# A change to a kernel

A Trainium2 kernel in raw Bass for eight cores. Each change is traced through the code before it is run; then its result is given, and at the end why.

## The inputs

From the reference program:

~~~python
D_MODEL = 1024
BATCH = 4
SEQ = 8192
DEPTH = 1
ATT_HEADS = 8
ATT_KV_HEADS = 2
ATT_HEAD_DIM = 64
WINDOW = 128
ATT_BLOCK = 128
RET_HEADS = 4
RET_QK_DIM = 64
RET_V_DIM = 128
RET_CHUNK = 128
ROT_BASE = 10000.0
ATT_WIDTH = ATT_HEADS * ATT_HEAD_DIM
ATT_KV_WIDTH = ATT_KV_HEADS * ATT_HEAD_DIM
RET_QK_WIDTH = RET_HEADS * RET_QK_DIM
RET_WIDTH = RET_HEADS * RET_V_DIM
MIX_WIDTH = ATT_WIDTH + RET_WIDTH
IN_SPLITS = (ATT_WIDTH, ATT_KV_WIDTH, ATT_KV_WIDTH, ATT_WIDTH,
             RET_QK_WIDTH, RET_QK_WIDTH, RET_WIDTH, RET_WIDTH)
IN_WIDTH = sum(IN_SPLITS)
RMS_EPS = 1e-6
GN_EPS = 1e-6
NEG_INF = -1e30
kernel_name = "hymba_swa_sink_retention_hybrid"
def setup_inputs(seed: int = 0) -> dict:
    key = jax.random.key(seed)
    ks = jax.random.split(key, 8)
    x = jax.random.normal(ks[0], (BATCH, SEQ, D_MODEL), jnp.float32)
    norm_g = 1.0 + 0.02 * jax.random.normal(ks[1], (DEPTH, D_MODEL), jnp.float32)
    w_in = jax.random.normal(ks[2], (DEPTH, D_MODEL, IN_WIDTH), jnp.float32) * D_MODEL ** -0.5
    att_sinks = 0.5 * jax.random.normal(ks[3], (DEPTH, ATT_HEADS), jnp.float32)
    ret_gn_g = 1.0 + 0.02 * jax.random.normal(ks[4], (DEPTH, RET_WIDTH), jnp.float32)
    w_out = jax.random.normal(ks[5], (DEPTH, MIX_WIDTH, D_MODEL), jnp.float32) * MIX_WIDTH ** -0.5
    final_g = 1.0 + 0.02 * jax.random.normal(ks[6], (D_MODEL,), jnp.float32)
    return {"x": x, "norm_g": norm_g, "w_in": w_in, "att_sinks": att_sinks,
            "ret_gn_g": ret_gn_g, "w_out": w_out, "final_g": final_g}
~~~

## The kernel

This version passes the check below. Parts that the changes do not touch are left out, as marked.

~~~python
import math
from contextlib import ExitStack
import numpy as np
import ml_dtypes
import concourse.bass as bass
import concourse.mybir as mybir
from concourse.bass_utils import run_bass_kernel_spmd
F32 = mybir.dt.float32
BF16 = mybir.dt.bfloat16
AF = mybir.ActivationFunctionType
ALU = mybir.AluOpType
AX = mybir.AxisListType
D = 1024
NCORES = 8
SEQ = 8192
HALF = SEQ // 2
CH = 128
RMS_EPS = 1e-6
GN_EPS = 1e-6
NEG = -30000.0
ATT_SCALE = 64 ** -0.5
A_RV, A_AK, A_AV, A_AQ = 0, 512, 640, 768
B_AZ, B_RZ, B_RQ, B_RK = 0, 512, 1024, 1280
WA = 1280
WB = 1536
WP = 1280
NX = 7
NTB = 5
NST = 3
NKV = 4
LAG = 2
PIECES = [(0, 0), (1, 0), (0, 1), (2, 0), (3, 0), (1, 1), (4, 0), (5, 0), (2, 1), (6, 0), (7, 0), (3, 1), (4, 1), (5, 1),
          (6, 1), (7, 1)]
NHD = 3
DE = D + 8
SEMS = (
# ... lines 37 to 49 left out
    def __init__(self, e):
        self.e = e
        self.level = {}
    def wait_ge(self, sem, n):
        if n > self.level.get(sem.name, 0):
            self.e.wait_ge(sem, n)
            self.level[sem.name] = n
def build_program(NP, NM):
    NT = NP + NM
    nc = bass.Bass("TRN2", target_bir_lowering=False)
    es = ExitStack()
    def dram(name, shape, dt, kind="ExternalInput"):
        return nc.dram_tensor(name, list(shape), dt, kind=kind).ap()
# ... lines 63 to 80 left out
    def sb(name, shape, dt):
        return es.enter_context(nc.sbuf_tensor(name, list(shape), dt))
    def slots(name, n, shape, dt):
        return [sb(f"{name}{i}", shape, dt) for i in range(n)]
# ... lines 85 to 118 left out
    rotw = sb("rotw0", [128, 512], F32)
    qkp = slots("qkp", 2, [128, 512], BF16)
    qT = slots("qT", 2, [128, 2, 128], BF16)
    kTp = slots("kTp", 2, [128, 2, 2, 128], BF16)
    rv = slots("rv", 3, [128, 512], BF16)
    gate_all = sb("gate", [128, 2048], F32)
    gate = [gate_all[:, i * 1024:(i + 1) * 1024] for i in range(2)]
    dkt = sb("dkt", [128, NP * 4], F32)
    dkr = sb("dkr", [128, 4 * 8], F32)
    ssq = sb("ssq", [128, 8], F32)
    rr = sb("rr", [128, 8], F32)
    PT = [[sb(f"PT{i}_{u}", [128, 1024], BF16) for u in range(2)] for i in range(2)]
    qk_pre = [PT[1][i // 2][:, (i % 2) * 512:(i % 2 + 1) * 512] for i in range(4)]
    sqq = sb("sqq0", [128, 512], BF16)
    sqk = sb("sqk0", [128, 128], BF16)
    Mq = slots("Mq", 2, [128, 2], F32)
    Mk = slots("Mk", 3, [128, 2], F32)
    tmpc = slots("tmpc", 2, [128, 8], F32)
    negC = slots("negC", 2, [128, 2], F32)
    osq = sb("osq0", [128, 4, 132], F32)
    esk = slots("esk", 2, [128, 8], F32)
    scD = slots("scD", 2, [128, 512], BF16)
    Sst = sb("Sst", [128, 2, 128], F32)
    Sdec = sb("Sdec", [128, 2, 128], F32)
    Sbf = slots("Sbfp", 2, [128, 2, 2, 128], BF16)
    den = slots("den", 2, [128, 16], F32)
    gns = slots("gns", 2, [128, 12], F32)
    gg = sb("gg0", [128, 512], F32)
    mix = slots("mix", 2, [128, D], BF16)
    mixT = slots("mixT", 2, [128, D], BF16)
    yy = slots("yy", 2, [128, DE], F32)
    stat2 = slots("stat2", 2, [128, 4], F32)
    ring = PT[0] + [mixT[0]] + hm + mix + [mixT[1]]
    NHS = len(ring)
    ring = [ring[(i - NP) % NHS] for i in range(NHS)]
    Gbf, GT = yy[0][:, 0:D].bitcast(BF16), yy[1][:, 0:D].bitcast(BF16)
    def hh(c):
        return ring[c % NHS]
    def r_col(c):
        return rst[:, c % 8:c % 8 + 1]
    ps = es.enter_context(nc.psum_tensor("ps", [128, 8 * 512], F32))
    bank = [ps[:, i * 512:(i + 1) * 512] for i in range(8)]
    RING = (0, 1, 2, 7)
    def ring_bank(k):
        return bank[RING[k % 4]]
    def pairs(m):
        return (3, 5) if m % 2 == 0 else (5, 3)
    def two(b):
        return ps[:, b * 512:(b + 2) * 512]
    s = {n: es.enter_context(nc.semaphore(n)) for n in SEMS}
    block = es.enter_context(nc.Block())
    def tbx(c):
        return (4, 0, 1, 2, 3)[(c - NP) % NTB]
    def hte_dve(c):
        return c < 6 or c % 3 != 2
    def n_hte(c, dve):
        return sum(1 for i in range(c + 1) if hte_dve(i) == dve)
    def piece_after(c):
        return 2 + (c - 5) // 5 * 2 + (c % 5 == 3) if c >= 5 and c % 5 in (1, 3) else None
    def piece_of(n):
        return PIECES[n - 2]
    def piece_at(i):
        return piece_after(i + LAG) if i + LAG < NP + 2 else None
    def values_at(i):
        n = piece_at(i)
        return piece_of(n)[0] if n is not None and piece_of(n)[1] == 0 else None
    def wait_rows(w, c):
        w.wait_ge(s["hh_d"], min(c + 1, NHD))
        if c >= NHD:
            w.wait_ge(s["hh_p"], c + 1 - NHD)
    def w_piece(n):
        return wstage[n % NST], s[f"ws{n % NST}"], 16 * (n // NST + 1)
    def sp_program(e):
        w = Passed(e)
        def load_x(c):
            if c >= NX:
                if c - NX < NP:
                    wait_rows(w, c - NX)
                    w.wait_ge(s["sqx"], c - NX + 1)
                else:
                    w.wait_ge(s["yy1"], c - NX - NP + 1)
            e.dma_start(out=xs[c % NX][:, 0:D], in_=x_d[c * CH:(c + 1) * CH, :]).then_inc(s[f"xl{c % NX}"], 16)
        def load_w(n):
            st, q, _ = w_piece(n)
            if n >= NST:
                free_stage(n - NST)
            if n < 2:
                e.dma_start(out=st[:, 0:1024], in_=wk_d[:, n * 1024:(n + 1) * 1024]).then_inc(q, 16)
            elif n < 18:
                kb, part = piece_of(n)
                e.dma_start(out=st[:, :], in_=wr_d[kb * 128:(kb + 1) * 128, part * WP:(part + 1) * WP]).then_inc(q, 16)
            else:
                kb = n - 18
                e.dma_start(out=st[:, 0:D], in_=wo_d[kb * 128:(kb + 1) * 128, :]).then_inc(q, 16)
        def free_stage(n):
            if n < 2:
                w.wait_ge(s["wk"], 4 * (n + 1))
            elif n < 18:
                kb, part = piece_of(n)
                if part == 0:
                    w.wait_ge(s["wv"], kb + 1)
                    w.wait_ge(s["wa"], kb + 1)
                else:
                    w.wait_ge(s["wb"], kb + 1)
            else:
                w.wait_ge(s["wo"], n - 18 + 1)
        def load_tb(c):
            if c < NP + NTB:
                if c > NP:
                    w.wait_ge(s["rotw"], NP // 2 - 4 + c - NP)
            else:
                w.wait_ge(s["rotw"], NP // 2 + c - NTB - NP + 1)
            e.dma_start(out=tb[tbx(c)], in_=tab_d[(c - NP) * CH:(c - NP + 1) * CH, :]).then_inc(s[f"tl{tbx(c)}"], 16)
        def load_cs(i):
            e.dma_start(out=gate_all[:, i * 512:(i + 1) * 512], in_=cs_d[:, i * 512:(i + 1) * 512]).then_inc(s[f"cs{i}"], 16)
        def load_xT(c):
            m = c - NP
            if m >= 2:
                w.wait_ge(s["hTc"], m - 1)
            elif m == 1:
                w.wait_ge(s["g"], NP - NHS + 1 + max(i for i in range(NHS) if ring[(NP - NHS + i) % NHS] in hm))
            e.dma_start(out=xT[m % 2], in_=xT_d[m * CH:(m + 1) * CH, :]).then_inc(s[f"xt{m % 2}"], 16)
        def store_r(c):
            n = c - NP + 1
            w.wait_ge(s["rstd"], n + 1)
            e.dma_start(out=r_d[n:n + 1, :].rearrange("o t -> t o"), in_=r_col(c)).then_inc(s[f"rs{n % 2}"], 16)
        def load_r(c):
            n = c - NP + 1
            w.wait_ge(s[f"rs{n % 2}"], 16 * (n // 2 + 1))
            if n >= 3:
                w.wait_ge(s["kT"], (n - 2))
            e.dma_start(out=Rb[n % 3][:, :], in_=r_d[n:n + 1, :].partition_broadcast(128)).then_inc(s[f"rl{n % 3}"], 16)
        load_x(0)
        e.dma_start(out=ident_bf[:, :], in_=idb_d[:, :]).then_inc(s["ident"], 16)
        e.dma_start(out=g_col[:, :], in_=g_d[:, :]).then_inc(s["gcol"], 16)
        load_w(0)
        load_w(1)
        load_x(1)
        e.dma_start(out=dkt[:, :], in_=dk_d[:, :]).then_inc(s["dkt"], 16)
        load_cs(0)
        for c in range(2, NP + 2):
            load_x(c)
            if piece_after(c) is not None:
                load_w(piece_after(c))
            if c in (7, 14, 21):
                load_cs(c // 7)
            if c == 10:
                e.dma_start(out=gn_col[:, 0:4], in_=gn_d[:, :]).then_inc(s["late0"], 16)
                e.dma_start(out=sinks[:, :], in_=snk_d[:, :]).then_inc(s["late1"], 16)
            if c == NP - 3:
                load_xT(NP)
        store_r(NP - 1)
        load_r(NP - 1)
        store_r(NP)
        load_r(NP)
        load_w(14)
        load_tb(NP)
        load_w(15)
        load_xT(NP + 1)
        load_w(16)
        store_r(NP + 1)
        load_w(17)
        for i, (t, d) in ((2, (cdtab, cd_d)), (3, (masks, msk_d)), (4, (causal, cz_d))):
            e.dma_start(out=t[:, :], in_=d[:, :]).then_inc(s[f"late{i}"], 16)
        load_r(NP + 1)
        load_x(NP + 2)
        load_tb(NP + 1)
        load_xT(NP + 2)
        load_w(18)
        load_x(NP + 3)
        load_tb(NP + 2)
        load_w(19)
        e.dma_start(out=fg_rep[:, :], in_=fg_d[:, :]).then_inc(s["late5"], 16)
        store_r(NP + 2)
        load_r(NP + 2)
        for n in range(20, 26):
            load_w(n)
        def store(m):
            w.wait_ge(s["fin"], m + 1)
            e.dma_start(out=out_d[m * CH:(m + 1) * CH, :], in_=yy[m % 2][:, 0:D]).then_inc(s[f"st{m % 2}"], 16)
        for t in range(NM):
            if t + 4 < NM:
                load_x(NP + t + 4)
            if t + 3 < NM:
                load_xT(NP + t + 3)
                load_tb(NP + t + 3)
                store_r(NP + t + 3)
            if t >= 3:
                store(t - 3)
            if t + 3 < NM:
                load_r(NP + t + 3)
        store(NM - 3)
        store(NM - 2)
        for h in range(2):
            w.wait_ge(s["fin"], NM + h)
            e.dma_start(out=out_d[(NM - 1) * CH:NM * CH, h * 512:(h + 1) * 512],
                        in_=yy[(NM - 1) % 2][:, h * 512:(h + 1) * 512]).then_inc(s[f"sl{h}"], 16)
        n0 = (NM - 1 + 1) // 2
        e.wait_ge(s["st0"], 16 * n0)
        e.wait_ge(s["st1"], 16 * (NM - 1 - n0))
        e.wait_ge(s["sl0"], 16)
        e.wait_ge(s["sl1"], 16)
    def pe_program(e):
        w = Passed(e)
        def rows_of(c):
            if c < NP:
                w.wait_ge(s["hTe_d"], n_hte(c, True))
                w.wait_ge(s["hTe_a"], n_hte(c, False))
            else:
                w.wait_ge(s["hTc"], c - NP + 1)
        def by_token(out, W, w0, n, c):
            for kb in range(8):
                last = e.matmul(out, lhsT=hT[c % 2][:, kb * 128:(kb + 1) * 128], rhs=W[:, kb, w0:w0 + n],
                                start=(kb == 0), stop=(kb == 7))
            return last
        def by_feature(out, W, w0, c):
            for kb in range(8):
                last = e.matmul(out, lhsT=W[:, kb, w0:w0 + 128], rhs=hT[c % 2][:, kb * 128:(kb + 1) * 128],
                                start=(kb == 0), stop=(kb == 7))
            return last
        def transposes(c):
            wait_rows(w, c)
            if c >= 2:
                w.wait_ge(s["hTe_d"], n_hte(c - 2, True))
                w.wait_ge(s["hTe_a"], n_hte(c - 2, False))
            if c == 0:
                w.wait_ge(s["ident"], 16)
            pb = bank[c % 2].bitcast(BF16)
            for kb in range(8):
                last = e.transpose(pb[:, kb * 128:(kb + 1) * 128], hh(c)[:, kb * 128:(kb + 1) * 128], ident_bf[:])
            last.then_inc(s["tp"], 1)
        def prefix_keys(c):
            b = bank[RING[2 + (c // 2) % 2]]
            rows_of(c)
            if c == 0:
                w.wait_ge(s["wk"], 8)
            if c % 2 == 0 and c >= 4:
                w.wait_ge(s["rotw"], c // 2 - 1)
            by_token(b[:, (c % 2) * 256:(c % 2 + 1) * 256], Wb, B_RK, 256, c).then_inc(s["kp"], 1)
        def prefix_state(c):
            w.wait_ge(s["qkb"], c // 2 + 1)
            for j in range(2):
                for half in range(2):
                    last = e.matmul(bank[3 + j * 2 + half],
                                    lhsT=qk_pre[(c // 2) % 4][:, (c % 2) * 256 + j * 128:(c % 2) * 256 + (j + 1) * 128],
                                    rhs=hh(c)[:, half * 512:(half + 1) * 512], start=(c == 0), stop=(c == NP - 1))
            last.then_inc(s["g"], 1)
        def key_value(c, b, done):
            by_feature(b[:, 0:128], Wa, A_AK, c)
            by_token(b[:, 128:256], Wa, A_AV, 128, c).then_inc(done, 1)
        for i in range(NP):
            if i >= 5:
                prefix_state(i - 5)
            transposes(i)
            if i >= 1:
                prefix_keys(i - 1)
        prefix_state(NP - 5)
        prefix_keys(NP - 1)
        w.wait_ge(s["wa"], 8)
        w.wait_ge(s["rotw"], NP // 2 - 1)
        key_value(NP - 1, bank[2], s["akav_p"])
        prefix_state(NP - 4)
        def project(j):
            c = NP + j
            b = ring_bank(0)
            rows_of(c)
            if j >= 1:
                w.wait_ge(s["grz"], j)
            else:
                w.wait_ge(s["hTe_d"], n_hte(NP - 2, True))
                w.wait_ge(s["hTe_a"], n_hte(NP - 2, False))
            for q in range(4):
                last = by_feature(b[:, q * 128:(q + 1) * 128], Wa, A_AQ + q * 128, c)
            last.then_inc(s["aq"], 1)
            if j == 0:
                w.wait_ge(s["sqk"], 1)
                w.wait_ge(s["rotw"], NP // 2)
                e.matmul(bank[7][:, 0:128], lhsT=ones_bf[:], rhs=sqk[:], start=True, stop=True).then_inc(s["nkp"], 1)
            else:
                w.wait_ge(s["qkTe"], 3 * j)
            key_value(c, ring_bank(1), s["akav"])
            if j > 0:
                queries_keys(j)
            if j == 0:
                w.wait_ge(s["Mk"], 1)
                w.wait_ge(s["wv"], 8)
            elif j <= 3:
                w.wait_ge(s["gaz"], j)
            else:
                w.wait_ge(s["yy1"], j - 3)
            by_token(ring_bank(3), Wa, A_RV, 512, c).then_inc(s["rvp"], 1)
            w.wait_ge(s["sqq"], j + 1)
            e.matmul(ring_bank(4)[:, 0:512], lhsT=ones_bf[:], rhs=sqq[:], start=True, stop=True).then_inc(s["nq"], 1)
            w.wait_ge(s["va"], j + 2)
            w.wait_ge(s["sqk"], j + 2)
            e.matmul(ring_bank(5)[:, 0:128], lhsT=ones_bf[:], rhs=sqk[:], start=True, stop=True).then_inc(s["nk"], 1)
        def queries_keys(j):
            if j == 0:
                w.wait_ge(s["kT"], 1)
                w.wait_ge(s["va"], 1)
                w.wait_ge(s["wb"], 8)
            elif j <= 2:
                w.wait_ge(s["rotw"], NP // 2 + j)
            elif j == 3:
                w.wait_ge(s["mixTe"], 1)
            else:
                w.wait_ge(s["yy0"], j - 3)
            by_token(ring_bank(2), Wb, B_RQ, 512, NP + j).then_inc(s["rqrk"], 1)
        def gates(j):
            c = NP + j
            w.wait_ge(s["rv"], j + 1)
            by_token(ring_bank(7), Wb, B_AZ, 512, c).then_inc(s["az"], 1)
            w.wait_ge(s["Mq"], j + 1)
            by_token(ring_bank(8), Wb, B_RZ, 512, c).then_inc(s["rz"], 1)
        def mix_transposes(m, b):
            w.wait_ge(s["mixr"], m + 1)
            w.wait_ge(s["rotw"], NP // 2 + min(m + 3, NM))
            if m == NM - 2:
                w.wait_ge(s["yy0"], m - 1)
            pb = b.bitcast(BF16)
            for kb in range(8):
                last = e.transpose(pb[:, kb * 128:(kb + 1) * 128], mix[m % 2][:, kb * 128:(kb + 1) * 128], ident_bf[:])
            last.then_inc(s["mt"], 1)
        def last_transposes(part, b):
            if part == 0:
                w.wait_ge(s["mixa"], NM)
                w.wait_ge(s["exp0"], NM)
            else:
                w.wait_ge(s["mixr"], NM)
                w.wait_ge(s["yy1"], NM - 2)
            pb = b.bitcast(BF16)
            for kb in range(4 * part, 4 * part + 4):
                last = e.transpose(pb[:, kb * 128:(kb + 1) * 128], mix[(NM - 1) % 2][:, kb * 128:(kb + 1) * 128], ident_bf[:])
            last.then_inc(s["mt"], 1)
        def query_key_transposes(j):
            p = ring_bank(9).bitcast(BF16)
            w.wait_ge(s["qkb"], NP // 2 + j + 1)
            w.wait_ge(s["Mk"], j + 2)
            for i in range(4):
                last = e.transpose(p[:, i * 128:(i + 1) * 128], qkp[j % 2][:, i * 128:(i + 1) * 128], ident_bf[:])
            last.then_inc(s["qkt"], 1)
        def scores(m):
            x, y = pairs(m)
            w.wait_ge(s["aqT"], m + 1)
            for blk, first in ((0, x), (1, y)):
                slot = (NP + m - 1 + blk) % NKV
                if blk == 0:
                    if m == 0:
                        w.wait_ge(s["gte_d"], 1)
                        w.wait_ge(s["gte_a"], 1)
                        w.wait_ge(s["late3"], 16)
                    else:
                        w.wait_ge(s["mixa"], m)
                else:
                    w.wait_ge(s["kT"], m + 2)
                    if m == 0:
                        w.wait_ge(s["s0"], 2)
                    else:
                        w.wait_ge(s["gg"], m)
                        w.wait_ge(s["sst"], 2 * m)
                masked = m == 0 and blk == 0
                for g in range(2):
                    if masked:
                        e.matmul(bank[first + g], lhsT=ident_bf[:], rhs=masks[:], start=True, stop=False)
                for g in range(2):
                    h = slice(g * 64, (g + 1) * 64)
                    last = e.matmul(bank[first + g], lhsT=kTa[slot][h, :], rhs=aqT[m % 2][h, :], start=not masked, stop=True)
                last.then_inc(s["sc0"] if blk == 0 else s["sc1"], 1)
        def retention_scores(m):
            b = bank[pairs(m)[0]]
            w.wait_ge(s["qkTe"], 3 * (m + 1))
            w.wait_ge(s["exp0"], m + 1)
            for j in range(2):
                for r in range(2):
                    q = r * 2 + j
                    last = e.matmul(b[:, q * 128:(q + 1) * 128], lhsT=kTp[m % 2][:, r, j, :], rhs=qT[m % 2][:, j, :],
                                    start=True, stop=True)
            last.then_inc(s["scT"], 1)
        def values(m):
            pair = two(pairs(m)[1])
            w.wait_ge(s["sel"], 2 * m + 1)
            w.wait_ge(s["va"], m + 2)
            for g in range(2):
                for j in range(4):
                    for blk in range(2):
                        last = e.matmul(pair[:, g * 512 + j * 65:g * 512 + (j + 1) * 65],
                                        lhsT=PT[m % 2][blk][:, g * 512 + j * 128:g * 512 + (j + 1) * 128],
                                        rhs=Vaug[(NP + m - 1 + blk) % NKV][:, g, :], start=(blk == 0), stop=(blk == 1))
            last.then_inc(s["pv"], 1)
        def retention_out(m):
            b = bank[pairs(m)[0]]
            w.wait_ge(s["scD"], m + 1)
            w.wait_ge(s["sbf"], 2 * (m + 1))
            for j in range(2):
                both = b.rearrange("p (r j e) -> p j r e", r=2, j=2)[:, j]
                e.matmul(both, lhsT=qT[m % 2][:, j, :], rhs=Sbf[m % 2][:, j, :, :], start=True, stop=False, skip_group_check=True)
                for r in range(2):
                    q = r * 2 + j
                    last = e.matmul(b[:, q * 128:(q + 1) * 128], lhsT=scD[m % 2][:, q * 128:(q + 1) * 128],
                                    rhs=rv[m % 3][:, q * 128:(q + 1) * 128], start=False, stop=True, skip_group_check=True)
            last.then_inc(s["orr"], 1)
        def state(m):
            b = bank[pairs(m)[0] + 1]
            for j in range(2):
                last = e.matmul(b[:, j * 256:(j + 1) * 256], lhsT=qkp[m % 2][:, (2 + j) * 128:(3 + j) * 128],
                                rhs=rv[m % 3][:].rearrange("p (r j e) -> p j r e", r=2, j=2)[:, j], start=True, stop=True)
            last.then_inc(s["kv"], 1)
# ... lines 526 to 546 left out
        def first_state_transposes():
            for j in range(2):
                w.wait_ge(s["gbf_a"], 2)
                w.wait_ge(s["gbf_d"], 2)
                pb = bank[3 + j].bitcast(BF16)
                for kb in range(8):
                    last = e.transpose(pb[:, kb * 128:(kb + 1) * 128],
                                       Gbf[:, j * 1024 + kb * 128:j * 1024 + (kb + 1) * 128], ident_bf[:])
                last.then_inc(s["gt"], 1)
        def first_state():
            for j in range(2):
                w.wait_ge(s["gte_d"] if j == 0 else s["gte_a"], 1)
                for kb in range(8):
                    last = e.matmul(bank[5][:, j * 256:(j + 1) * 256],
                                    lhsT=GT[:, j * 1024 + kb * 128:j * 1024 + (kb + 1) * 128],
                                    rhs=Wa[:, kb, A_RV:A_RV + 512].rearrange("p (r j e) -> p j r e", r=2, j=2)[:, j],
                                    start=(kb == 0), stop=(kb == 7))
            last.then_inc(s["gf"], 1)
# ... lines 565 to 584 left out
            retention_out(t)
            query_key_transposes(t + 1)
            if t >= 2:
                output(t - 2, out_banks)
        m = NM - 1
        scores(m)
        retention_scores(m)
        mix_transposes(m - 1, ring_bank(6))
        output(m - 2, (ring_bank(0), ring_bank(1)))
        values(m)
        retention_out(m)
        output(m - 1, out_banks)
        x, y = pairs(m)
        last_transposes(0, bank[x + 1])
        last_transposes(1, ring_bank(1))
        output(m, (bank[y], bank[y + 1]), 0, 4)
        output(m, (bank[y], bank[y + 1]), 4, 8)
    def act_program(e):
        w = Passed(e)
        def square_x(c):
            sx = c % NX
            w.wait_ge(s[f"xl{sx}"], 16 * (c // NX + 1))
            if c == 0:
                w.wait_ge(s["ebias"], 1)
            if 8 <= c < NP + 8:
                w.wait_ge(s["rr"], (c - 8) // 2 + 1)
            if c >= NP + 7:
                w.wait_ge(s["rstd"], c - 6 - NP)
            if c >= 1:
                w.wait_ge(s["sqx"], c)
            if c >= NP + 6:
                w.wait_ge(s["sqy"], c - NP - 5)
            e.activation(out=junk[:, 0:D + 1], in_=xs[sx][:, 0:D + 1], func=AF.Square,
                         accum_out=ssq[:, c % 8:c % 8 + 1]).then_inc(s["sqx"], 1)
        def evict_rows(c):
            w.wait_ge(s["tp"], c + 1)
            if c >= 2:
                w.wait_ge(s["kp"], c - 1)
            e.activation(out=hT[c % 2][:], in_=bank[c % 2].bitcast(BF16)[:, 0:1024], func=AF.Copy).then_inc(s["hTe_a"], 1)
        def cast_keys(n):
            st, q, v = w_piece(n)
            w.wait_ge(q, v)
            w.wait_ge(s["gs"], 1)
            for i in range(4):
                kb = n * 4 + i
                e.activation(out=Wb[:, kb, B_RK:WB], in_=st[:, i * 256:(i + 1) * 256], func=AF.Copy,
                             scale=g_col[:, kb:kb + 1]).then_inc(s["wk"], 1)
        def cast_rest(n):
            st, q, v = w_piece(n)
            kb, part = piece_of(n)
            col = g_col[:, kb:kb + 1]
            w.wait_ge(q, v)
            if part == 0:
                e.activation(out=Wa[:, kb, A_AK:WA], in_=st[:, A_AK:WA], func=AF.Copy, scale=col).then_inc(s["wa"], 1)
            else:
                w.wait_ge(s["gh"], 1)
                e.activation(out=Wb[:, kb, 0:B_RK], in_=st[:, :], func=AF.Copy, scale=gh_col[:, kb:kb + 1]).then_inc(s["wb"], 1)
        def cast_out(kb):
            st, q, v = w_piece(18 + kb)
            w.wait_ge(q, v)
            if kb < 4:
                e.activation(out=Wo[:, kb, :], in_=st[:, 0:D], func=AF.Copy).then_inc(s["wo"], 1)
            else:
                w.wait_ge(s["gnc"], 1)
                e.activation(out=Wo[:, kb, :], in_=st[:, 0:D], func=AF.Copy, scale=gn_col[:, kb:kb + 1]).then_inc(s["wo"], 1)
        def square_queries(j):
            w.wait_ge(s["aqT"], j + 1)
            if j >= 1:
                w.wait_ge(s["nq"], j)
            e.activation(out=sqq[:], in_=aqT[j % 2][:], func=AF.Square).then_inc(s["sqq"], 1)
        def evict_values(c, b):
            n = c - NP + 1
            w.wait_ge(s["rstd"], n + 1)
            if n >= 1:
                w.wait_ge(s["akav"], n)
            w.wait_ge(s["kT"], n + 1)
            e.activation(out=Vaug[c % NKV][:, :, 0:64], in_=b[:, 128:256].rearrange("p (g d) -> p g d", g=2),
                         func=AF.Copy, scale=r_col(c)).then_inc(s["va"], 1)
            if n >= 2:
                w.wait_ge(s["nk"], n - 1)
            elif n == 1:
                w.wait_ge(s["nkp"], 1)
            e.activation(out=sqk[:], in_=kTa[c % NKV][:], func=AF.Square).then_inc(s["sqk"], 1)
        def evict_rv(j):
            w.wait_ge(s["rvp"], j + 1)
            e.activation(out=rv[j % 3][:], in_=ring_bank(3), func=AF.Copy, scale=r_col(NP + j)).then_inc(s["rv"], 1)
        def evict_mix(m):
            w.wait_ge(s["mt"], m + 1)
            if m >= 2:
                w.wait_ge(s["o1"], m - 1)
            e.activation(out=mixT[m % 2][:], in_=ring_bank(6).bitcast(BF16)[:, 0:1024], func=AF.Copy).then_inc(s["mixTe"], 1)
        def evict_queries_keys(j):
            w.wait_ge(s["qkt"], j + 1)
            if j >= 2:
                w.wait_ge(s["orr"], j - 1)
            p = ring_bank(9).bitcast(BF16).rearrange("p (a t) -> p a t", t=128)
            if j == 0:
                w.wait_ge(s["setup"], 1)
            e.activation(out=qT[j % 2][:], in_=p[:, 0:2, :], func=AF.Copy).then_inc(s["qkTe"], 1)
            for r in range(2):
                h = slice(r * 64, (r + 1) * 64)
                e.activation(out=kTp[j % 2][h, r, :, :], in_=p[h, 2:4, :], func=AF.Copy).then_inc(s["qkTe"], 1)
        def gates(j):
            for gi in range(2):
                w.wait_ge(s["az"] if gi == 0 else s["rz"], j + 1)
                e.activation(out=gate[j % 2][:, gi * 512:(gi + 1) * 512], in_=ring_bank(7 + gi), func=AF.Tanh,
                             scale=r_col(NP + j)).then_inc(s["tanh"], 1)
        def exponentials(m, blk):
            w.wait_ge(s["sc0"] if blk == 0 else s["sc1"], m + 1)
            w.wait_ge(s["negC"], m + 1)
            e.activation(out=PT[m % 2][blk][:], in_=two(pairs(m)[blk]), func=AF.Exp, bias=negC[m % 2][:, 0:1],
                         scale=ATT_SCALE).then_inc(s["exp0"] if blk == 0 else s["exp1"], 1)
        def sink(m):
            if m == 0:
                w.wait_ge(s["late1"], 16)
            e.activation(out=esk[m % 2][:], in_=sinks[:], func=AF.Exp, bias=negC[m % 2][:, 0:1], scale=1.0).then_inc(s["esk"], 1)
        def square_retention(m):
            w.wait_ge(s["orr"], m + 1)
            if m >= 1:
                w.wait_ge(s["gns"], m)
            e.activation(out=osq[:, :, 0:128], in_=bank[pairs(m)[0]].rearrange("p (h e) -> p h e", h=4),
                         func=AF.Square).then_inc(s["osq"], 1)
        def state(m):
            if m == 0:
                w.wait_ge(s["s0"], 2)
            else:
                w.wait_ge(s["sst"], 2 * m)
            if m >= 2:
                w.wait_ge(s["orr"], m - 1)
            for r in range(2):
                h = slice(r * 64, (r + 1) * 64)
                e.activation(out=Sbf[m % 2][h, :, r, :], in_=Sst[h, :, :], func=AF.Copy).then_inc(s["sbf"], 1)
        def square_y(m):
            w.wait_ge(s["yy1"], m + 1)
            if m >= 1:
                w.wait_ge(s["sqy"], m)
            w.wait_ge(s["sqx"], min(NT, NP + m + 6) if m < NM - 6 else NT)
            e.activation(out=junk[:, 0:D + 1], in_=yy[m % 2][:, 0:D + 1], func=AF.Square,
                         accum_out=stat2[m % 2][:, 0:1]).then_inc(s["sqy"], 1)
        square_x(0)
        cast_keys(0)
        cast_keys(1)
        square_x(1)
        square_x(2)
        square_x(3)
        for i in range(NP):
            if not hte_dve(i):
                evict_rows(i)
            if i + 4 < NP + 2:
                square_x(i + 4)
            if piece_at(i) is not None:
                cast_rest(piece_at(i))
        for i in range(NP, NP + 2):
            if piece_at(i) is not None:
                cast_rest(piece_at(i))
        w.wait_ge(s["akav_p"], 1)
        evict_values(NP - 1, bank[2])
        square_queries(0)
        evict_values(NP, ring_bank(1))
        evict_rv(0)
        cast_rest(14)
        for i in range(2):
            w.wait_ge(s["g"], NP)
            e.activation(out=Gbf[:, 2 * i * 512:(2 * i + 1) * 512], in_=bank[3 + 2 * i], func=AF.Copy).then_inc(s["gbf_a"], 1)
        cast_rest(15)
        w.wait_ge(s["gt"], 2)
        e.activation(out=GT[:, 1024:2048], in_=bank[4].bitcast(BF16)[:, 0:1024], func=AF.Copy).then_inc(s["gte_a"], 1)
        cast_rest(16)
        cast_rest(17)
        exponentials(0, 0)
        sink(0)
        exponentials(0, 1)
        square_x(NP + 2)
        gates(0)
        evict_queries_keys(0)
        cast_out(0)
        square_queries(1)
        evict_values(NP + 1, ring_bank(1))
        for kb in range(1, 4):
            cast_out(kb)
        for t in range(NM):
            j, c = t + 1, NP + t + 3
            if t > 0:
                exponentials(t, 0)
                sink(t)
                exponentials(t, 1)
            if t >= 3:
                square_y(t - 3)
            if 1 < j < NM:
                square_queries(j)
                evict_values(NP + j, ring_bank(1))
            if c < NT:
                square_x(c)
            if j < NM:
                evict_rv(j)
            if t == 0:
                state(0)
            if 1 <= t:
                evict_mix(t - 1)
            if j < NM:
                gates(j)
            square_retention(t)
            if j < NM:
                evict_queries_keys(j)
                state(j)
            if t < 2:
                cast_out(4 + 2 * t)
                cast_out(5 + 2 * t)
            elif t == 2:
                w.wait_ge(s["late5"], 16)
                e.activation(out=fg_rep[:], in_=fg_rep[:], func=AF.Copy, scale=math.sqrt(D)).then_inc(s["fgs"], 1)
        square_y(NM - 3)
        w.wait_ge(s["mt"], NM)
        w.wait_ge(s["o1"], NM - 2)
        e.activation(out=mixT[(NM - 1) % 2][:, 0:512], in_=bank[pairs(NM - 1)[0] + 1].bitcast(BF16)[:, 0:512],
                     func=AF.Copy).then_inc(s["mixTe"], 1)
        square_y(NM - 2)
        square_y(NM - 1)
    def dve_program(e):
        w = Passed(e)
        def rows(c):
            w.wait_ge(s[f"xl{c % NX}"], 16 * (c // NX + 1))
            e.tensor_copy(out=hh(c)[:], in_=xs[c % NX][:, 0:D]).then_inc(s["hh_d"], 1)
        def norm_squared(p):
            q = 2 * p % 8
            if p >= 4:
                w.wait_ge(s["dkr"], p - 3)
            w.wait_ge(s["sqx"], 2 * p + 2)
            e.reciprocal(out=rr[:, q:q + 2], in_=ssq[:, q:q + 2]).then_inc(s["rr"], 1)
        def key_scale(p):
            w.wait_ge(s["rr"], p + 1)
            w.wait_ge(s["dkt"], 16)
            if p >= 4:
                w.wait_ge(s["gen"], 2 * (p - 3))
            q = 2 * p % 8
            e.tensor_tensor(out=dkr[:, q * 4:q * 4 + 8].rearrange("p (c h) -> p c h", c=2),
                            in0=dkt[:, p * 8:p * 8 + 8].rearrange("p (c h) -> p c h", c=2),
                            in1=rr[:, q:q + 2].unsqueeze(2).to_broadcast([128, 2, 4]), op=ALU.mult).then_inc(s["dkr"], 1)
        def evict_rows(c):
            w.wait_ge(s["tp"], c + 1)
            if c >= 2:
                w.wait_ge(s["kp"], c - 1)
            e.tensor_copy(out=hT[c % 2][:], in_=bank[c % 2].bitcast(BF16)[:, 0:1024]).then_inc(s["hTe_d"], 1)
        def value_parts(kb):
            st, q, n = w_piece(2 + PIECES.index((kb, 0)))
            return g_col[:, kb:kb + 1], st[:, 0:512].rearrange("p (h e) -> p h e", h=4), q, n
        def value_sum(kb):
            col, v, q, n = value_parts(kb)
            w.wait_ge(q, n)
            if kb >= 1:
                w.wait_ge(s["wv"], kb)
            e.tensor_reduce(out=vmean[:], in_=v, axis=AX.X, op=ALU.add).then_inc(s["rvsum"], 1)
        def value_mean(kb):
            w.wait_ge(s["gs"], 1)
            w.wait_ge(s["rvsum"], kb + 1)
            e.tensor_scalar(out=vmean[:], in0=vmean[:], scalar1=g_col[:, kb:kb + 1], scalar2=1.0 / 128, op0=ALU.mult,
                            op1=ALU.mult).then_inc(s["rvmean"], 1)
        def centred_values(kb):
            col, v, _, _ = value_parts(kb)
            w.wait_ge(s["rvmean"], kb + 1)
            e.scalar_tensor_tensor(out=Wa[:, kb, 0:512].rearrange("p (h e) -> p h e", h=4), in0=v, scalar=col,
                                   in1=vmean[:].unsqueeze(2).to_broadcast([128, 4, 128]), op0=ALU.mult,
                                   op1=ALU.subtract).then_inc(s["wv"], 1)
        def rotation_products(n, b, t3, u4, w4):
            src = b.rearrange("p (g t i) -> p g t i", g=8, t=2)
            cC = tb[t3][:, 0:256].rearrange("p (g i) -> p g i", g=8)
            cS = tb[t3][:, 256:512].rearrange("p (g i) -> p g i", g=8)
            w.wait_ge(s["qkb"], n)
            e.tensor_tensor(out=u4, in0=src, in1=cC.unsqueeze(2).to_broadcast([128, 8, 2, 32]), op=ALU.mult).then_inc(s["rotu"], 1)
            e.tensor_tensor(out=w4, in0=src, in1=cS.unsqueeze(2).to_broadcast([128, 8, 2, 32]), op=ALU.mult).then_inc(s["rotw"], 1)
        def rotation_sums(n, u4, w4, outs, split):
            w.wait_ge(s["rotw"], n + 1)
            e.tensor_tensor(out=outs[0], in0=split(u4[:, :, 0, :]), in1=split(w4[:, :, 1, :]), op=ALU.subtract).then_inc(s["qka"], 1)
            e.tensor_tensor(out=outs[1], in0=split(w4[:, :, 0, :]), in1=split(u4[:, :, 1, :]), op=ALU.add).then_inc(s["qkb"], 1)
        u4 = rotu[:].rearrange("p (g t i) -> p g t i", g=8, t=2)
        w4 = rotw[:].rearrange("p (g t i) -> p g t i", g=8, t=2)
        def prefix_products(p):
            w.wait_ge(s["kp"], 2 * p + 2)
            w.wait_ge(s["gen"], 2 * p + 2)
            rotation_products(p, bank[RING[2 + p % 2]], p % 4, u4, w4)
        def prefix_sums(p):
            o = qk_pre[p % 4].rearrange("p (g t i) -> p g t i", g=8, t=2)
            rotation_sums(p, u4, w4, [o[:, :, t, :] for t in range(2)], lambda v: v)
        def rotate_main(j):
            o = qkp[j % 2][:].rearrange("p (g t i) -> p g t i", g=8, t=2)
            w.wait_ge(s["rqrk"], j + 1)
            w.wait_ge(s[f"tl{tbx(NP + j)}"], 16 * (j // NTB + 1))
            w.wait_ge(s["tbr"], j + 1)
            rotation_products(NP // 2 + j, ring_bank(2), tbx(NP + j), u4, w4)
            if j >= 2:
                w.wait_ge(s["qkt"], j - 1)
                w.wait_ge(s["kv"], j - 1)
            rotation_sums(NP // 2 + j, u4, w4,
                     [o[:, :, t, :] for t in range(2)], lambda v: v)
        def evict_queries(j):
            w.wait_ge(s["aq"], j + 1)
            w.wait_ge(s[f"rl{(j + 1) % 3}"], 16 * ((j + 1) // 3 + 1))
            if j >= 2:
                w.wait_ge(s["sc1"], j - 1)
            e.tensor_tensor(out=aqT[j % 2][:].rearrange("p (j t) -> p j t", j=4),
                            in0=ring_bank(0).rearrange("p (j t) -> p j t", j=4),
                            in1=Rb[(j + 1) % 3][:].unsqueeze(1).to_broadcast([128, 4, 128]), op=ALU.mult).then_inc(s["aqT"], 1)
        def evict_keys(c, b):
            n = c - NP + 1
            w.wait_ge(s[f"rl{n % 3}"], 16 * (n // 3 + 1))
            if n >= 1:
                w.wait_ge(s["akav"], n)
            if n >= NKV:
                w.wait_ge(s["sc1"], n - NKV + 1)
            e.tensor_tensor(out=kTa[c % NKV][:], in0=b[:, 0:128], in1=Rb[n % 3][:], op=ALU.mult).then_inc(s["kT"], 1)
        def key_norm(n, c, b):
            e.tensor_reduce(out=Mk[c % 3][:, 0:1], in_=b[:, 0:128], axis=AX.X, op=ALU.max).then_inc(s["Mk"], 1)
        def query_norm(j):
            w.wait_ge(s["nq"], j + 1)
            e.tensor_reduce(out=Mq[j % 2][:, 0:1], in_=ring_bank(4)[:, 0:512], axis=AX.X, op=ALU.max).then_inc(s["Mq"], 1)
        def gate(j, gi):
            o = gate_slot(j, gi)
            w.wait_ge(s["tanh"], 2 * j + gi + 1)
            e.scalar_tensor_tensor(out=o, in0=o, scalar=1.0, in1=ring_bank(7 + gi), op0=ALU.add,
                                   op1=ALU.mult).then_inc(s["gaz"] if gi == 0 else s["grz"], 1)
        def gate_slot(j, gi):
            return gate_all[:, (j % 2) * 1024 + gi * 512:(j % 2) * 1024 + (gi + 1) * 512]
        def key_max(j):
            w.wait_ge(s["nk"], j + 1)
            key_norm(j + 1, NP + j, ring_bank(5))
        def key_pair(j):
            c, T = NP + j, tmpc[j % 2]
            w.wait_ge(s["Mk"], j + 2)
            e.tensor_tensor(out=T[:, 0:1], in0=Mk[c % 3][:, 0:1], in1=Mk[(c - 1) % 3][:, 0:1], op=ALU.max).then_inc(s["t1"], 1)
        def norm_sum(j):
            T = tmpc[j % 2]
            w.wait_ge(s["t1"], j + 1)
            w.wait_ge(s["Mq"], j + 1)
            e.tensor_tensor(out=T[:, 2:3], in0=T[:, 0:1], in1=Mq[j % 2][:, 0:1], op=ALU.add).then_inc(s["t2"], 1)
        def bound(j):
            w.wait_ge(s["t2"], j + 1)
            if j == 0:
                w.wait_ge(s["sk3"], 1)
            e.tensor_scalar(out=negC[j % 2][:, 0:1], in0=tmpc[j % 2][:, 2:3], scalar1=cst[:, 2:3], scalar2=negsinkmax[:],
                            op0=ALU.mult, op1=ALU.min).then_inc(s["negC"], 1)
        def causal_scores(m):
            w.wait_ge(s["scT"], m + 1)
            if m == 0:
                w.wait_ge(s["late4"], 16)
            e.tensor_tensor(out=scD[m % 2][:], in0=bank[pairs(m)[0]], in1=causal[:], op=ALU.mult).then_inc(s["scD"], 1)
        def weights_of(m):
            v = two(pairs(m)[1]).rearrange("p (g x) -> p g x", g=2)[:, :, 0:260].rearrange("p g (j d) -> p g j d", j=4)
            return v, den[m % 2]
        def denominator(m):
            v, d = weights_of(m)
            w.wait_ge(s["pv"], m + 1)
            w.wait_ge(s["esk"], m + 1)
            e.tensor_tensor(out=d[:].rearrange("p (t g j) -> p t g j", t=2, g=2)[:, 0], in0=v[:, :, :, 64],
                            in1=esk[m % 2][:].rearrange("p (g j) -> p g j", g=2), op=ALU.add).then_inc(s["den"], 1)
        def inverse(m):
            d = den[m % 2]
            w.wait_ge(s["den"], m + 1)
            e.reciprocal(out=d[:, 8:16], in_=d[:, 0:8]).then_inc(s["rec"], 1)
        def gate_weights(m):
            ga = gate_slot(m, 0).rearrange("p (h d) -> p h d", h=8)
            w.wait_ge(s["rec"], m + 1)
            w.wait_ge(s["gaz"], m + 1)
            e.scalar_tensor_tensor(out=ga, in0=ga, scalar=r_col(NP + m), in1=den[m % 2][:, 8:16].unsqueeze(2).to_broadcast([128, 8, 64]),
                                   op0=ALU.mult, op1=ALU.mult).then_inc(s["ga"], 1)
        def attention_mix(m):
            v, _ = weights_of(m)
            w.wait_ge(s["ga"], m + 1)
            if m >= 2:
                w.wait_ge(s["mt"], m - 1)
            e.tensor_tensor(out=mix[m % 2][:, 0:512].rearrange("p (g j d) -> p g j d", g=2, j=4), in0=v[:, :, :, 0:64],
                            in1=gate_slot(m, 0).rearrange("p (g j d) -> p g j d", g=2, j=4), op=ALU.mult).then_inc(s["mixa"], 1)
        def gated_retention(m):
            w.wait_ge(s["osq"], m + 1)
            w.wait_ge(s["grz"], m + 1)
            if m >= 1:
                w.wait_ge(s["mixr"], m)
            e.scalar_tensor_tensor(out=gg[:], in0=bank[pairs(m)[0]], scalar=r_col(NP + m), in1=gate_slot(m, 1), op0=ALU.mult,
                                   op1=ALU.mult).then_inc(s["gg"], 1)
        def next_state(m, r):
            h = slice(r * 64, (r + 1) * 64)
            kv = bank[pairs(m)[0] + 1].rearrange("p (j r e) -> p j r e", j=2, r=2)
            w.wait_ge(s["kv"], m + 1)
            w.wait_ge(s["sbf"], 2 * (m + 1))
            w.wait_ge(s["sdec"], m + 1)
            e.tensor_tensor(out=Sst[h, :, :], in0=Sdec[h, :, :], in1=kv[h, :, r, :], op=ALU.add).then_inc(s["sst"], 1)
        def group_norm(m):
            w.wait_ge(s["osq"], m + 1)
            e.tensor_reduce(out=gns[m % 2][:, 0:4], in_=osq[:, :, 0:129], axis=AX.X, op=ALU.add).then_inc(s["gns"], 1)
        def retention_mix(m):
            w.wait_ge(s["gpow"], m + 1)
            w.wait_ge(s["gg"], m + 1)
            e.tensor_tensor(out=mix[m % 2][:, 512:1024].rearrange("p (h e) -> p h e", h=4),
                            in0=gg[:].rearrange("p (h e) -> p h e", h=4),
                            in1=gns[m % 2][:, 8:12].unsqueeze(2).to_broadcast([128, 4, 128]), op=ALU.mult).then_inc(s["mixr"], 1)
        def residual(m):
            x, y = pairs(NM - 1)
            banks = {NM - 3: (ring_bank(0), ring_bank(1)), NM - 1: (bank[y], bank[y + 1])}.get(m, (ring_bank(10), ring_bank(11)))
            for half in range(2):
                w.wait_ge(s["o0"] if half == 0 else s["o1"], m + 1)
                if m >= 2:
                    w.wait_ge(s[f"st{m % 2}"], 16 * (m // 2))
                e.tensor_tensor(out=yy[m % 2][:, half * 512:(half + 1) * 512], in0=banks[half],
                                in1=xs[(NP + m) % NX][:, half * 512:(half + 1) * 512], op=ALU.add).then_inc(
                                    s["yy0"] if half == 0 else s["yy1"], 1)
        def finish(m):
            w.wait_ge(s["ypow"], m + 1)
            if m == 0:
                w.wait_ge(s["fgs"], 1)
            y = yy[m % 2]
            for a, z in ((0, D),) if m < NM - 1 else ((0, 512), (512, D)):
                e.scalar_tensor_tensor(out=y[:, a:z], in0=y[:, a:z], scalar=stat2[m % 2][:, 2:3], in1=fg_rep[:, a:z],
                                       op0=ALU.mult, op1=ALU.mult).then_inc(s["fin"], 1)
# ... lines 997 to 1103 left out
    def pool_program(e):
# ... lines 1105 to 1120 left out
        def rows(c):
            w.wait_ge(s[f"xl{c % NX}"], 16 * (c // NX + 1))
            if c >= NHS:
                w.wait_ge(s["g"], c - NHS + 1)
            e.tensor_copy(out=hh(c)[:], in_=xs[c % NX][:, 0:D]).then_inc(s["hh_p"], 1)
        def row_scale(c):
            w.wait_ge(s["sqx"], c + 1)
            e.tensor_tensor(out=r_col(c), in0=ssq[:, c % 8:c % 8 + 1], in1=neghalf[:, 0:1], op=ALU.pow).then_inc(s["rstd"], 1)
        def decayed_state(m):
            if m == 0:
                w.wait_ge(s["late2"], 16)
                w.wait_ge(s["s0"], 2)
            else:
                w.wait_ge(s["sst"], 2 * m)
            e.tensor_tensor(out=Sdec[:], in0=Sst[:], in1=cdtab[:].rearrange("p (j x) -> p j x", j=2), op=ALU.mult).then_inc(s["sdec"], 1)
        def scaled_table(j):
            c = NP + j
            w.wait_ge(s[f"tl{tbx(c)}"], 16 * (j // NTB + 1))
            w.wait_ge(s["rstd"], j + 2)
            e.tensor_scalar(out=tb[tbx(c)], in0=tb[tbx(c)], scalar1=r_col(c), scalar2=None, op0=ALU.mult).then_inc(s["tbr"], 1)
        def transposed_rows(c):
            m = c - NP
            w.wait_ge(s[f"xt{m % 2}"], 16 * (m // 2 + 1))
            if m < 2:
                w.wait_ge(s["kp"], NP - 1 + m)
                if m == 1:
                    w.wait_ge(s["akav_p"], 1)
            else:
                w.wait_ge(s["rz"], m - 1)
            e.tensor_copy(out=hT[c % 2][:], in_=xT[m % 2]).then_inc(s["hTc"], 1)
        def prefix_table(p):
            c = 2 * p
            w.wait_ge(s[f"cs{c // 8}"], 16)
            w.wait_ge(s["dkr"], p + 1)
            if p >= 4:
                w.wait_ge(s["rotw"], p - 3)
            for k in range(2):
                o = tb[p % 4][:, k * 256:(k + 1) * 256].rearrange("p (c h i) -> p c h i", c=2, h=4)
                cs = gate_all[:, c * 64:(c + 2) * 64].rearrange("p (c k i) -> p k c i", c=2, k=2)[:, k]
                dk = dkr[:, c % 8 * 4:c % 8 * 4 + 8].rearrange("p (c h) -> p c h", c=2)
                e.tensor_tensor(out=o, in0=cs.unsqueeze(2).to_broadcast([128, 2, 4, 32]),
                                in1=dk.unsqueeze(3).to_broadcast([128, 2, 4, 32]), op=ALU.mult).then_inc(s["gen"], 1)
        def band(m, blk):
            w.wait_ge(s["exp0"] if blk == 0 else s["exp1"], m + 1)
            sgn, op = (1, ALU.is_gt) if blk == 0 else (-1, ALU.is_ge)
            p = PT[m % 2][blk][:]
            e.affine_select(out=p, in_=p, pattern=[[0, 8], [-sgn, 128]], compare_op=op, fill=0.0, base=0,
                            channel_multiplier=sgn).then_inc(s["sel"], 1)
        def group_scale(m):
            w.wait_ge(s["gns"], m + 1)
            if m >= 2:
                w.wait_ge(s["mixr"], m - 1)
            G = gns[m % 2]
            e.tensor_tensor(out=G[:, 8:12], in0=G[:, 0:4], in1=neghalf[:, 0:4], op=ALU.pow).then_inc(s["gpow"], 1)
        def out_scale(m):
            w.wait_ge(s["sqy"], m + 1)
            if m >= 2:
                w.wait_ge(s["fin"], m - 1)
            st = stat2[m % 2]
            e.tensor_tensor(out=st[:, 2:3], in0=st[:, 0:1], in1=neghalf[:, 0:1], op=ALU.pow).then_inc(s["ypow"], 1)
# ... lines 1181 to 1218 left out
def _perm_ret_qk():
    idx = []
    for h in range(4):
        base = h * 64
        idx += [base + 2 * i for i in range(32)] + [base + 2 * i + 1 for i in range(32)]
    return np.array(idx)
def _head_order():
    return np.concatenate([np.arange(128) + 128 * (2 * j + r) for r in range(2) for j in range(2)])
def _prefix_tables(pos0_list):
    theta = (1.0 / (10000.0 ** np.linspace(0.0, 1.0, 32, dtype=np.float32))).astype(np.float32)
    gam = 1.0 - 2.0 ** (-5.0 - np.arange(4, dtype=np.float64))
    n_all = len(pos0_list)
    cs = np.zeros((128, n_all, 2, 32), np.float32)
    dk = np.zeros((128, n_all, 4), np.float32)
    for n, p0 in enumerate(pos0_list):
        pos = (p0 + np.arange(128)).astype(np.float32)
        ang = pos[:, None] * theta[None, :]
        cs[:, n, 0], cs[:, n, 1] = np.cos(ang), np.sin(ang)
        dk[:, n] = gam[None, :] ** ((n_all - 1 - n) * 128.0 + 127.0 - np.arange(128.0)[:, None]) / 8.0
    return cs.reshape(128, n_all * 64), dk.reshape(128, n_all * 4)
# ... lines 1239 to 1254 left out
def _static_consts():
# ... lines 1256 to 1259 left out
    t4 = lambda a: np.tile(a, (1, 4))
# ... lines 1261 to 1303 left out
def _shared(norm_g, w_in, att_sinks, ret_gn_g, w_out, final_g):
    sc = _static_consts()
    wk, wr, wo = _prep_weights(w_in, w_out)
    rep = lambda v: np.ascontiguousarray(np.broadcast_to(np.asarray(v, np.float32).reshape(1, -1), (128, np.asarray(v).size)))
    common = dict(w_k=wk, w_r=wr, w_o=wo, g_col=np.ascontiguousarray(np.asarray(norm_g, np.float32).reshape(8, 128).T), fg_rep=rep(final_g), gn_col=np.ascontiguousarray(np.asarray(ret_gn_g, np.float32).reshape(-1)[_head_order()].reshape(4, 128).T),
                  sinks_rep=rep(att_sinks), causal01=sc["causal"], cdtab=sc["cdtab"],
                  ident_bf=sc["ident"].astype(ml_dtypes.bfloat16))
    return dict(sc=sc, common=common)
_PROG = {}
def kernel(x, norm_g, w_in, att_sinks, ret_gn_g, w_out, final_g):
    x = np.asarray(x, np.float32)
    B = x.shape[0]
    NP = NM = HALF // CH
# ... lines 1317 to 1330 left out
~~~

## The check

Each version is built for the chip and then run in the instruction-level simulator with its race detector on. The run must end, and the outputs must be finite and agree with the reference within bounds. A version can fail by a data race, a semaphore race, a deadlock, NaN or inf, wrong values, a read of memory that it has not written, or a refusal by the build. The simulator fills memory that was never written with NaN and refuses most reads of bytes that still belong to an earlier tile.

## Change 1, to the kernel above

~~~diff
--- before.py
+++ after.py
@@ -291,8 +291,7 @@
         e.dma_start(out=fg_rep[:, :], in_=fg_d[:, :]).then_inc(s["late5"], 16)
         store_r(NP + 2)
         load_r(NP + 2)
-        for n in range(20, 26):
-            load_w(n)
+        load_w(20)
         def store(m):
             w.wait_ge(s["fin"], m + 1)
             e.dma_start(out=out_d[m * CH:(m + 1) * CH, :], in_=yy[m % 2][:, 0:D]).then_inc(s[f"st{m % 2}"], 16)
@@ -307,6 +306,9 @@
                 store(t - 3)
             if t + 3 < NM:
                 load_r(NP + t + 3)
+            if t < 2:
+                for n in range(21 + 3 * t, min(24 + 3 * t, 26)):
+                    load_w(n)
         store(NM - 3)
         store(NM - 2)
         for h in range(2):
@@ -757,11 +759,8 @@
         square_x(NP + 2)
         gates(0)
         evict_queries_keys(0)
-        cast_out(0)
         square_queries(1)
         evict_values(NP + 1, ring_bank(1))
-        for kb in range(1, 4):
-            cast_out(kb)
         for t in range(NM):
             j, c = t + 1, NP + t + 3
             if t > 0:
@@ -781,6 +780,9 @@
                 state(0)
             if 1 <= t:
                 evict_mix(t - 1)
+            if t == 2:
+                cast_out(6)
+                cast_out(7)
             if j < NM:
                 gates(j)
             square_retention(t)
@@ -788,8 +790,8 @@
                 evict_queries_keys(j)
                 state(j)
             if t < 2:
-                cast_out(4 + 2 * t)
-                cast_out(5 + 2 * t)
+                for kb in range(3 * t, 3 * t + 3):
+                    cast_out(kb)
             elif t == 2:
                 w.wait_ge(s["late5"], 16)
                 e.activation(out=fg_rep[:], in_=fg_rep[:], func=AF.Copy, scale=math.sqrt(D)).then_inc(s["fgs"], 1)
~~~

### Trace

1. The hunks, in order.
 - SP: `for n in range(20, 26): load_w(n)` before the main loop becomes `load_w(20)`. It touches `wstage`, `ws0..2` and the wait on `wo`.
 - SP: inside `for t in range(NM)`, after `load_r(NP + t + 3)`, trips 0 and 1 issue `load_w` for `range(21 + 3 * t, min(24 + 3 * t, 26))`.
 - ACT: `cast_out(0)` and the loop over 1..3 leave the prologue. `square_queries(1)` now follows `evict_queries_keys(0)` directly.
 - ACT: at t == 2, `cast_out(6)` and `cast_out(7)` come after `evict_mix(1)` and before `gates(3)`.
 - ACT: for t < 2 the tail casts `3 * t` to `3 * t + 2` in place of two casts from 4 on. `Wo` and `wo` are touched.

2. Coverage. Loads: t=0 gives 21, 22, 23; t=1 gives range(24, 26), so 24, 25. With 18, 19 and 20 ahead, all of 18..25 are issued once, in order. Casts: t=0 gives 0, 1, 2; t=1 gives 3, 4, 5; t=2 gives 6, 7. All eight are there in rising order, so `wo` = kb+1 still means that rows up to kb are cast. `free_stage` uses `s["wo"], n - 18 + 1` with that meaning.

3. Stage slots and DMA counts. `w_piece` gives slot n % 3 and level 16 * (n // 3 + 1).
 - 18, 19, 20: slots 0, 1, 2 at 112.
 - 21, 22, 23: slots 0, 1, 2 at 128.
 - 24, 25: slots 0, 1 at 144.

 Load 21 overwrites slot 0 after `wo` >= 1, that is after cast 0 has read it. Load 24 follows `wo` >= 4 (cast 3), load 25 `wo` >= 5 (cast 4), and load 20 `wb` >= 8 (piece 17 is (7, 1)). Each cast waits for the full level first, so no two DMAs are in flight on one `ws` semaphore. The Trainium skill's DMA page says that only the full count shows the data has landed; the levels used are full counts.

4. Can SP and ACT lock each other at t=0? SP blocks in load 21 on `wo` >= 1, at the tail of ACT's trip 0. Before that tail ACT needs `square_x(NP+3)`, whose `load_x(NP + 3)` is issued ahead of the loop, then `rvp`, `az`, `rz`, `orr`, `qkt` and `sst` for j=1. Those rest on xT, tb and r of NP+1, all issued before the loop. Casts 0..2 need loads 18..20, also issued. ACT therefore reaches the tail and SP proceeds through 22 (`wo` >= 2) and 23 (`wo` >= 3).

5. Trip 1. SP issues `load_x(NP+5)`, xT, tb, `store_r` and `load_r` of NP+4, then waits for `wo` >= 4. `store_r(NP+4)` needs `rstd` >= 6, hence ACT's `square_x(NP+4)` in trip 1, whose load went out in SP's trip 0. ACT's tail casts 3, 4, 5 need loads 21..23, issued in SP's trip 0. xT and tb for NP+3, which project(3) needs, were issued in trip 0 too. No cycle appears.

6. Trip 2 on ACT. Cast 6 needs load 24 (`wo` >= 4) and cast 7 load 25 (`wo` >= 5); both levels are reached at the end of ACT's trip 1. `square_x(NP+5)` uses a load issued in SP's trip 1 before its weight waits. SP cannot hold ACT there.

7. Does PE hold ACT before cast 6? The first consumer of `Wo` is `output(t - 2, out_banks)` at t=2, last in PE's trip after `query_key_transposes(t + 1)`. Ahead of cast 6 ACT waits for `sc0`, `sc1` of m=2, `aqT` and `akav` for j=3, `rvp` >= 4, and `mt` >= 2. The middle of PE's loop is left out, so the place of `mix_transposes(1)` in trip 2 is not printed; ACT's unchanged order, with `evict_mix(t - 1)` before `gates(j)`, whose results PE's side needs, puts it within that trip. What follows the casts on ACT (`gates(3)`, `evict_queries_keys(3)`) cannot hold them up. So a wait of output(0) for the last casts can be met.

8. Is `Wo` read before casts 6 and 7 finish? The body of `output` is left out, its waits included. A question arises because the old order placed casts 4..7 before `exponentials(2, 0)`, and `retention_scores(2)` waits for `exp0` >= 3; in the old text this alone, with ACT's strict FIFO, covered all of `Wo`. That cover no longer reaches casts 6 and 7. Whether `output` also waits on `wo` is not printed. The semaphore `wo` has its own count per kb, but the one printed waiter is `free_stage`, which goes no further than 5. No printed line shows a missing wait, so this stays a risk and not a finding.

9. SP now runs ahead of its old place: before, load 25 kept it until cast 4. Do the earlier loads overwrite live data? NP = 32.
 - `load_x(36)`: slot 1, previous tenant c=29; `wait_rows(29)` and `sqx` >= 30 close it.
 - `load_xT(35)`: m=3, slot 1, waits for `hTc` >= 2, so chunk m=1 has been copied.
 - `load_tb(35)`: `tbx` gives 2; waits for `rotw` >= 15, the product of p=14, last prefix user of tb[2]. `load_tb(36)`: slot 3, `rotw` >= 16, p=15.

10. `load_r(35)`: n=4 writes `Rb[1]`. Readers of its old content are `evict_keys(NP)` and `evict_queries(0)`. The first is closed by `kT` >= 2. The second is not named by a wait, and the DVE order lies in left-out lines. The chain through `rs0` >= 48 settles it: store 4 needs `rstd` >= 5, which needs `square_x(35)`; ACT issues that after `square_queries(0)`, which waits for `aqT` >= 1. `Rb[1]` is therefore free.

11. The moved neighbours on ACT. `square_queries(1)` waits for `aqT` >= 2 and `nq` >= 1, so `sqq` is free; `evict_values(NP+1)` waits for `rstd`, `akav`, `kT` and `nk` >= 1. The removed casts carried only waits on `ws` and, from kb=4, `gnc`. `gnc` is now first waited for in trip 1, through the same `Passed` object, which skips only levels already met. Operands are as before: SBUF fp32 in, `Wo` out, with `gn_col` as scale.

12. Next to casts 6 and 7: `evict_mix(1)` writes `mixT[1]`, and `gates(3)` reads `ring_bank(7)` and `ring_bank(8)`; the casts touch only `wstage[0]`, `wstage[1]`, `gn_col` and `Wo`. The t == 2 branch for `fg_rep` still runs after them, its DMA issued before the loop. Nothing overlaps.

13. Weighing. The loads, slots, counts, SP/ACT waits and the earlier SP reuse all close on printed lines. The riskiest new access is PE's first read of `Wo` rows 6 and 7 in output(0), now soon after their casts; rising `wo` counts can cover it, but the closing wait is in the left-out body. The forecast is that the version passes, with that as the main doubt.

Verdict before the run: it passes the check (chance of passing: 87 in 100).

### Result

The version passed the check.

## Why change 1 passed

A near version deadlocked:

~~~text
DeadlockException: Deadlock detected!
simulate(): machine quiescent with 5 timeline(s) still parked — deadlock:
  Core 0: ACT waits for SP, SP waits for ACT.
  Core 0: ACT is stuck at I-6461 (EventSemaphore, just before kernel.py:617): xl1 (Sem101) is 80 and must be >= 96. SP I-11063 (DMACopy, kernel.py:200) would add 16, but comes 4 instructions after I-11059, where SP is stuck; 3 more instructions would add to it.
  Core 0: SP is stuck at I-11059 (EventSemaphore, just before kernel.py:212): wo (Sem155) is 4 and must be >= 5. ACT I-6485 (Activation, kernel.py:649) would add 1, but comes 24 instructions after I-6461, where ACT is stuck; 3 more instructions would add to it.
[cut]
~~~

From that version to this one:

~~~diff
--- before.py
+++ after.py
@@ -292,6 +292,5 @@
         store_r(NP + 2)
         load_r(NP + 2)
-        for n in range(20, 26):
-            load_w(n)
+        load_w(20)
         def store(m):
             w.wait_ge(s["fin"], m + 1)
@@ -308,4 +307,7 @@
             if t + 3 < NM:
                 load_r(NP + t + 3)
+            if t < 2:
+                for n in range(21 + 3 * t, min(24 + 3 * t, 26)):
+                    load_w(n)
         store(NM - 3)
         store(NM - 2)
@@ -779,4 +781,7 @@
             if 1 <= t:
                 evict_mix(t - 1)
+            if t == 2:
+                cast_out(6)
+                cast_out(7)
             if j < NM:
                 gates(j)
@@ -786,5 +791,5 @@
                 state(j)
             if t < 2:
-                for kb in range(4 * t, 4 * t + 4):
+                for kb in range(3 * t, 3 * t + 3):
                     cast_out(kb)
             elif t == 2:
~~~

It could most easily have broken between SP's weight loads and its x loads. SP issues in order, and `free_stage` holds load 25 until `wo` >= 5, which is cast 4. ACT casts kb 4 in the tail of trip 1, after `square_x(c)` with c = 36, and 36 uses slot 1 at level 96.

The near version issued loads 20 to 25 before the main loop, while `range(4 * t, 4 * t + 4)` already put cast 4 in trip 1. SP stuck at `wo` 4, below 5, could not reach `load_x(NP + t + 4)` of trip 0. ACT stuck at `xl1` 80, below 96, could not reach cast 4. The message names this pair.

Here, of loads 20 to 25, only load 20 precedes the loop. `range(21 + 3 * t, min(24 + 3 * t, 26))` puts 21 to 23 after trip 0's load of x(36). Loads 24 and 25 come after trip 1's load of x(37). Loads 21 to 23 wait for casts 0 to 2, in ACT's trip 0 tail; 24 and 25 wait for casts 3 and 4, in its trip 1 tail. Cast 4 stays in trip 1 in both versions, so the moved loads, and not the new split of the casts, remove the fault. The kernel before both versions held loads 20 to 25 in front too, but its cast 4 stood in trip 0, ahead of `square_x(36)`.

The trace in hindsight. Steps 4 and 5 decided it: `load_x(36)` precedes every load whose wait needs a cast of trip 0 or 1, and the near version's message shows that very pair. Step 6 closes x(37) likewise.

One small slip: step 11, "with `gn_col` as scale", holds only for kb 4 to 7; kb 0 to 3 have no scale. The other slots, levels and counts recount correctly, 112, 128, 144 and `wo` 1 to 5 among them.

Step 7 on the place of `mix_transposes(1)` and step 8 on the waits in `output` rested on left-out lines. The pass settles both doubts for the simulator; it shows no race on `Wo` rows 6 and 7. A chip was not run.

To carry over. When casts that free staging slots move later on one engine, check that the queue blocked on their count has already issued every load the casting engine needs before it reaches them.
